# A change to a kernel

A Trainium2 kernel in raw Bass. Each change is traced through the code before it is run; then its result is given, and at the end why.

## The inputs

From the reference program:

~~~python
D_MODEL = 1024
BATCH = 1
SEQ = 1024
DEPTH = 2
DEC_BATCH = 8
DEC_SEQ = 1
PAST_LEN = 4096
PAGE_SIZE = 128
N_META = 16
N_A_LAYERS = DEPTH // 2
N_B_LAYERS = DEPTH - N_A_LAYERS
POOL_WINDOWS = (2, 4, 8, 16)
N_POOL_GROUPS = len(POOL_WINDOWS)
POOL_GROUP = D_MODEL // N_POOL_GROUPS
POOL_HIST = max(POOL_WINDOWS) - 1
N_HEADS = 8
QK_NOPE = 128
QK_ROPE = 64
V_HEAD = 128
Q_LORA = 384
KV_LORA = 256
ROPE_THETA = 10000.0
D_FF = -(-8 * D_MODEL // (3 * 256)) * 256
ALPHA = (2 * DEPTH) ** 0.25
BETA = (8 * DEPTH) ** -0.25
Q_BLOCK = 128
LN_EPS = 1e-5
RMS_EPS = 1e-6
SM_SCALE = (QK_NOPE + QK_ROPE) ** -0.5
kernel_name = "yoco_pool_mla_decoder_step"
_drawn_inputs = setup_inputs
def setup_inputs(seed: int = 0) -> dict:
    key = jax.random.key(seed)
    ks = jax.random.split(key, 24)
    n_pages = PAST_LEN // PAGE_SIZE
    n_used = DEC_BATCH * n_pages
    n_pool_pages = n_used + n_used // 4
    def nrm(k, shape, scale):
        return jax.random.normal(k, shape, jnp.float32) * scale
    page_table = jax.random.permutation(ks[5], n_pool_pages)[:n_used].reshape(DEC_BATCH, n_pages).astype(jnp.int32)
    return {
        'x_prompt': nrm(ks[0], (BATCH, SEQ, D_MODEL), 1.0),
        'x_sample': nrm(ks[1], (DEC_BATCH, DEC_SEQ, D_MODEL), 1.0),
        'state_pool': nrm(ks[2], (N_A_LAYERS, DEC_BATCH, POOL_HIST, D_MODEL), 1.0),
        'cache_ckv': nrm(ks[3], (n_pool_pages, PAGE_SIZE, KV_LORA), 1.0),
        'cache_kpe': nrm(ks[4], (n_pool_pages, PAGE_SIZE, QK_ROPE), 1.0),
        'page_table': page_table,
        'meta_tokens': nrm(ks[6], (N_META, D_MODEL), 1.0),
        'ln_g': 1.0 + nrm(ks[7], (DEPTH, 2, D_MODEL), 0.01),
        'ln_b': nrm(ks[8], (DEPTH, 2, D_MODEL), 0.01),
        'pool_w': nrm(ks[9], (N_A_LAYERS, N_POOL_GROUPS, POOL_GROUP, POOL_GROUP), POOL_GROUP ** -0.5 * BETA),
        'pool_scale': 1.0 + nrm(ks[10], (N_A_LAYERS, D_MODEL), 0.1),
        'w_gate': nrm(ks[11], (DEPTH, D_MODEL, D_FF), D_MODEL ** -0.5),
        'w_up': nrm(ks[12], (DEPTH, D_MODEL, D_FF), D_MODEL ** -0.5),
        'w_down': nrm(ks[13], (DEPTH, D_FF, D_MODEL), D_FF ** -0.5 * BETA),
        'wq_a': nrm(ks[14], (N_B_LAYERS, D_MODEL, Q_LORA), D_MODEL ** -0.5),
        'q_norm': 1.0 + nrm(ks[15], (N_B_LAYERS, Q_LORA), 0.01),
        'wq_b': nrm(ks[16], (N_B_LAYERS, Q_LORA, N_HEADS * (QK_NOPE + QK_ROPE)), Q_LORA ** -0.5),
        'wo': nrm(ks[17], (N_B_LAYERS, N_HEADS * V_HEAD, D_MODEL), (N_HEADS * V_HEAD) ** -0.5 * BETA),
        'wkv_a': nrm(ks[18], (D_MODEL, KV_LORA + QK_ROPE), D_MODEL ** -0.5),
        'kv_norm': 1.0 + nrm(ks[19], (KV_LORA,), 0.01),
        'wkv_b': nrm(ks[20], (KV_LORA, N_HEADS, QK_NOPE + V_HEAD), KV_LORA ** -0.5),
    }
def setup_inputs(seed=0):
    import zlib
    import numpy as np
    out = dict(_drawn_inputs(seed))
    spreads = {}
    factors = {'cache_ckv': 5.899,
     'cache_kpe': 8.0,
     'ln_g': 2.744,
     'ln_b': 2.685,
     'q_norm': 8.0,
     'kv_norm': 5.781}
    for name, (base, spread) in spreads.items():
        noise = np.random.default_rng([zlib.crc32(name.encode()), seed]).standard_normal(out[name].shape)
        drawn = base * np.exp(spread * noise) if base else spread * noise
        out[name] = __import__('jax').numpy.asarray(drawn.astype(out[name].dtype))
    for name, factor in factors.items():
        out[name] = (out[name] * factor).astype(out[name].dtype)
    return out
~~~

## The kernel

This version passes the check below. Parts that the changes do not touch are left out, as marked.

~~~python
from contextlib import ExitStack
import numpy as np
import concourse.bass as bass
from concourse import mybir
from concourse.alu_op_type import AluOpType as ALU
F32 = mybir.dt.float32
F32R = mybir.dt.float32r
I32 = mybir.dt.int32
ACT = mybir.ActivationFunctionType
AX = mybir.AxisListType
P = 128
BANK = 512
# ... lines 13 to 19 left out
def rope_angles(pos, half):
    inv = (ROPE_THETA ** (-np.arange(half) / half)).astype(np.float32)
    ang = (np.asarray(pos, np.float32)[:, None] * inv[None, :]).astype(np.float32).astype(np.float64)
    return np.cos(ang).astype(np.float32), np.sin(ang).astype(np.float32)
# ... lines 24 to 36 left out
def kept_constants(n_heads, n_samples, past, half, scale):
# ... lines 38 to 55 left out
    cos, sin = rope_angles([past], half)
    two = np.stack([np.tile(cos[0], 4), np.tile(np.concatenate([-sin[0], sin[0]]), 2)], 1)
# ... lines 58 to 84 left out
def rope_rows(seq, ns, nm, past, half):
    tiles = seq // P
    out = np.zeros((P, tiles + 1, 4 * half), np.float32)
    cos, sin = rope_angles(nm + np.arange(seq), half)
    all4 = np.concatenate([cos, cos, -sin, sin], 1)
    out[:, :tiles] = all4.reshape(tiles, P, 4 * half).transpose(1, 0, 2)
    cos, sin = rope_angles([past] * ns + list(range(nm)), half)
    out[:ns + nm, tiles] = np.concatenate([cos, cos, -sin, sin], 1)
    return out.reshape(P, -1)
def rope_columns(seq, nm, half, scale):
    cos, sin = rope_angles(nm + np.arange(seq), half)
    c = np.tile((cos * np.float32(scale)).T, (4, 1))
# ... lines 97 to 99 left out
class Sems:
    STAGES = ("mix", "ffn0", "att", "ffn1")
    def __init__(self, ctx, nc, tiles, steps):
# ... lines 103 to 105 left out
        every.update({n: 2 * tiles + 1 for n in ("turned", "turned_hi", "turned_lo")})
        every.update(gain_in=32, norm_steps=7 * rows + 2, unit_done=2 * rows, unit_taken=2 * rows)
# ... lines 108 to 113 left out
    def shared(self, name):
# ... lines 115 to 117 left out
        before = self.STAGES[:self.STAGES.index(stage)]
        return rest, sum(self.totals[b].get(rest, 0) for b in before)
# ... lines 120 to 127 left out
    def __init__(self, eng, sem, base=0):
        self.eng, self.sem, self.base, self.n = eng, sem, base, 0
# ... lines 130 to 135 left out
def hi_part(act, hi, src, scale=1.0):
    return act.activation(hi, src, ACT.Copy, scale=scale)
def lo_part(dve, lo, src, hi, scale=None):
    if scale is None:
        return dve.tensor_tensor(lo, src, hi.bitcast(F32), ALU.subtract)
    return dve.scalar_tensor_tensor(out=lo, in0=src, scalar=scale, in1=hi.bitcast(F32),
                                    op0=ALU.mult, op1=ALU.subtract)
# ... lines 143 to 171 left out
def dve_add_unit(dve, k, ph, u, t, e, nt, scaled, chain):
# ... lines 173 to 175 left out
    ps = k.ps[:, unit_bank(2 * t + e), :]
    def add(part):
        if scaled:
            return dve.scalar_tensor_tensor(out=row, in0=row, scalar=ALPHA, in1=part, op0=ALU.mult, op1=ALU.add)
# ... lines 180 to 202 left out
def newton_rsqrt(dve, r, root, var_eps, tmp, chain):
    chain.link(dve.reciprocal(r, root))
    chain.link(dve.tensor_scalar(tmp, var_eps, r, r, ALU.mult, ALU.mult))
    chain.link(dve.tensor_scalar(tmp, tmp, -0.5, 1.5, ALU.mult, ALU.add))
    chain.link(dve.tensor_scalar(r, r, tmp, None, ALU.mult))
def dve_row_scale(dve, k, ph, t, nt, chain):
# ... lines 209 to 213 left out
    dve.tensor_scalar(k.shift[0:n, col], k.mean_var[0:n, t, 0:1], k.scale[0:n, col], -1.0,
                      ALU.mult, ALU.mult).then_inc(k.s[ph + "_scale"], 1)
# ... lines 216 to 221 left out
def pool_gain_bias(pool, k, ph, t, nt):
# ... lines 223 to 227 left out
    pool.tensor_tensor(row, row, k.gain[0:n, :], ALU.mult).then_inc(k.s[ph + "_gained"], 1)
# ... lines 229 to 263 left out
        src = k.ps[:, turn_bank(k, t, 0), 0:k.kc * nt].rearrange("p (j n) -> p j n", j=k.kc)
# ... lines 265 to 270 left out
    for n, src, hi, _ in turned_parts(k, ph, t, nt):
# ... lines 272 to 274 left out
    for n, src, hi, lo in turned_parts(k, ph, t, nt):
        dve.wait_ge(*k.s.at(ph + "_turned_hi", n + 1))
        lo_part(dve, lo, src, hi).then_inc(k.s[ph + "_turned_lo"], 1)
def pe_norm_stage(pe, k, ph, nt, units, turn, between=None):
    for step in range(k.tiles + 4):
        if step <= k.tiles:
            units(step)
        if between is not None:
# ... lines 283 to 285 left out
def act_norm_stage(act, k, ph, nt, turn, extra=None):
    for step in range(k.tiles + 4):
        if extra is not None:
# ... lines 289 to 295 left out
def dve_norm_stage(dve, k, ph, nt, turn, scaled, unit0=0, extra=None):
    chain = Chain(dve, *k.s.at(ph + "_norm_steps", 0))
    for step in range(k.tiles + 5):
        if turn and 4 <= step:
            dve_turned_lo(dve, k, ph, step - 4, nt)
        if extra is not None:
# ... lines 302 to 335 left out
def mixer_fold_gain(eng, k):
    chain = Chain(eng, k.s["pool_fold_steps"])
    eng.wait_ge(k.s["pool_w_in"], 32)
    for h in range(2):
        ins = eng.tensor_tensor(k.pool_raw[:, h:k.kc:2, :], k.pool_raw[:, h:k.kc:2, :],
                                k.pool_gain[:, :].rearrange("p (g e) -> p g e", g=4), ALU.mult)
# ... lines 342 to 353 left out
def mixer_pe(pe, k):
# ... lines 355 to 381 left out
    def unit(t, e):
        u = 2 * t + e
        if u == 0:
            pe.wait_ge(s["pool_w_lo"], 2)
        pe.wait_ge(s["pooled_lo"], 2 * t + 1 + e)
        pe_unit_free(pe, k, "mix", u)
        for g in (2 * e, 2 * e + 1):
            cols = slice((g % 2) * 256, (g % 2 + 1) * 256)
            for h in range(2):
                kc = 2 * g + h
                w = (k.pool_hi[:, kc, :], k.pool_lo[:, kc, :])
                if t < k.tiles:
                    mm = product(pe, k.ps[:, unit_bank(u), cols],
                                 (k.pooled_hi[:, t % 2, kc, :], k.pooled_lo[:, t % 2, kc, :]), w, h == 0, h == 1)
                else:
                    mm = product_tail(pe, k.ps[0:LO + nt, unit_bank(u), cols], k.pooled_tail[:, kc, 0:LO + nt],
                                      w, h == 0, h == 1)
        mm.then_inc(s["mix_unit_done"], 1)
    pool_half(0, 0)
    pool_half(0, 1)
    def units(t):
        for e in range(2):
            if t < k.tiles:
                pool_half(t + 1, e)
            unit(t, e)
# ... lines 407 to 410 left out
        src = k.ps[:, POOLED_BANKS[half], :].rearrange("p (j n) -> p j n", j=4)
        return (src, k.pooled_hi[:, t % 2, 4 * half:4 * half + 4, :], k.pooled_lo[:, t % 2, 4 * half:4 * half + 4, :])
    src = k.ps[:, POOLED_BANKS[half], 0:4 * nt].rearrange("p (j n) -> p j n", j=4)
# ... lines 414 to 460 left out
class Ffn:
# ... lines 462 to 485 left out
    def steps_of(self, eng, body, last):
# ... lines 487 to 492 left out
        last()
# ... lines 494 to 503 left out
    def sp(self, sp):
# ... lines 505 to 520 left out
        def body(st, par):
            if isinstance(st, int) and st == 0:
                plan = [("g", 0), ("g", 1), ("g", 2)]
            elif isinstance(st, int) and st == self.steps - 1:
# ... lines 525 to 559 left out
    def weights(self, eng, st, chunk_slot, act):
        first = isinstance(st, int) and st == 0
        last = isinstance(st, int) and st == self.steps - 1
# ... lines 563 to 568 left out
        elif not last:
            self.split_gate_up(eng, st, 4, 2 * st + 2, 0, act)
    def gate_up(self, pe, st, slot, p):
        k, ps = self.k, self.k.ps
# ... lines 573 to 590 left out
    def pe(self, pe):
        k, nt, ps = self.k, self.nt, self.k.ps
# ... lines 593 to 619 left out
        last = self.steps - 1
        self.steps_of(pe, body, lambda: pe_norm_stage(pe, k, self.ph, nt, lambda t: down(last, last % 2, t),
                                                      self.layer == 0, self.latent_products(pe)))
    def act(self, act):
# ... lines 624 to 640 left out
        def body(st, par):
# ... lines 642 to 648 left out
            if isinstance(st, int) and st == 0:
                for t in range(k.tiles + 1):
                    row = rows_of(k, t, nt)
                    act.wait_ge(*k.s.at(self.x_ph + "_turned", 17))
                    act.activation(row, row, ACT.Copy, scale=ALPHA).then_inc(self.s("x_scaled"), 1)
        def last():
            self.split_down(act, self.steps - 1, 4, self.steps - 1, True)
            act_norm_stage(act, k, self.ph, nt, self.layer == 0, lambda step: self.latent_weights(act, step, True))
        self.steps_of(act, body, last)
    def dve(self, dve):
        k, nt = self.k, self.nt
        def mul(st, slot, p):
# ... lines 661 to 666 left out
            dve.tensor_tensor(k.hidden[:, g % 2, 0:b - a], k.silu[:, g % 2, 0:b - a], k.ps[:, 2 * (g % 2) + 1, 0:b - a],
                              ALU.mult).then_inc(self.s("h_mul"), 1)
# ... lines 669 to 688 left out
        def last():
# ... lines 690 to 692 left out
        self.steps_of(dve, body, last)
# ... lines 694 to 754 left out
def latent_unit(pe, k, u):
# ... lines 756 to 765 left out
    bank = unit_bank(u)
    for kc in range(k.kc):
        hi, lo = k.lat_w(4 * (u // half) + kc // 2)
        wt = (hi[:, kc % 2, :], lo[:, kc % 2, :])
        if t < k.tiles:
            rows = slice(t * P, (t + 1) * P)
            mm = product(pe, k.ps[:, bank, 0:w], (k.xt_hi[:, kc, rows], k.xt_lo[:, kc, rows]), wt,
                         kc == 0, kc == k.kc - 1)
        else:
            mm = product_tail(pe, k.ps[0:LO + nt, bank, 0:w], k.xt_tail[:, kc, 0:LO + nt], wt,
# ... lines 776 to 799 left out
    ps = k.ps[:, u % 4, 0:LAT_BLOCKS * n].rearrange("p (b n) -> p b n", b=LAT_BLOCKS)
# ... lines 801 to 835 left out
def latent_dve(dve, k):
# ... lines 837 to 841 left out
        ps = k.ps[:, unit_bank(u), 0:w]
# ... lines 843 to 850 left out
    def finish(u):
# ... lines 852 to 860 left out
        chain.link(dve.tensor_scalar(k.lat_var[0:n, col], k.lat_ss[0:n, col], 1.0 / rms, RMS_EPS, ALU.mult, ALU.add))
        newton_rsqrt(dve, k.lat_scale[0:n, col], k.lat_root[0:n, col], k.lat_var[0:n, col], k.lat_newton[0:n, col], chain)
        ins = dve.scalar_tensor_tensor(out=out[:, 0:rms], in0=x[:, 0:rms], scalar=k.lat_scale[0:n, col],
                                       in1=gain[0:n, 0:rms], op0=ALU.mult, op1=ALU.mult)
# ... lines 865 to 869 left out
        ins = dve.tensor_tensor(out[:, r:r + 2 * h], x[:, r:r + 2 * h], table[:, 0:2 * h], ALU.mult)
        dve.tensor_tensor(k.rope_tmp[0:n, 0:h], x[:, r + h:r + 2 * h], table[:, 2 * h:3 * h], ALU.mult)
        chain.link(dve.tensor_tensor(k.rope_tmp[0:n, h:2 * h], x[:, r:r + h], table[:, 3 * h:4 * h], ALU.mult))
        chain.link(dve.tensor_tensor(out[:, r:r + 2 * h], out[:, r:r + 2 * h], k.rope_tmp[0:n, 0:2 * h], ALU.add))
        dve.tensor_copy(out[:, r + 2 * h:r + 4 * h], out[:, r:r + 2 * h]).then_inc(s["lat_ready"], 1)
    def lo(u):
        dve.wait_ge(s["lat_hi"], u + 1)
        src, hi, lo, sample = latent_parts(k, u)
        if sample is not None:
# ... lines 879 to 889 left out
            finish(step - 1)
        if step >= 4:
            lo(step - 4)
def latent_pool(pool, k):
    pool.wait_ge(*k.s.at("ffn0_unit_done", 18 * k.ffn[0].steps))
    end = k.nm + k.seq
    for part in range(2):
        pool.memset(k.lat[:, part, 0:LAT_BLOCKS, end:k.keys].bitcast(F32), 0.0).then_inc(k.s["lat_pads"], 1)
def values_slot(h):
    return h % 3
# ... lines 900 to 929 stand in the diff
def score_pieces(k, i):
    w = k.nm + P * (i + 1)
    n = -(-w // BANK)
    if w % n:
        w = k.keys
    return n, w // n
def fills_of(i):
    blocks = [(b, b) for b in range(i + 2)]
    if i % 2:
        blocks[-1] = (i + 1, EXTRA_SLOT)
    return [blocks[a:a + 4] for a in range(0, len(blocks), 4)]
def runs_of(fill):
    runs = []
    for place, (b, slot) in enumerate(fill):
        if runs and runs[-1][1] + runs[-1][2] == slot:
            runs[-1][2] += 1
        else:
            runs.append([place, slot, 1])
# ... lines 948 to 953 left out
def heads_sp(sp, k):
# ... lines 955 to 991 left out
    sp.wait_ge(s["sq_taken"], 6 * (k.heads // 2))
def split_own(eng, k, h, act):
    s = k.s
    for n, (raw, parts) in enumerate(((k.wn_raw(h), k.wn), (k.wk_raw(h), k.wk))):
        if act:
            if n == 0:
                eng.wait_ge(*s.at("lat_raw_in%d" % (h % 2), 32 + 32 * (h // 2 + 1)))
                if h:
                    last = max(v for u, v in k.unit_no.items() if u[0] in ("qn", "kn") and u[1] == h - 1)
                    eng.wait_ge(s["hd_unit_done"], last + 1)
# ... lines 1002 to 1005 left out
def split_rotary(eng, k, j, act):
    s = k.s
    if act:
        eng.wait_ge(s["lat_raw_in%d" % (2 + j % 2)], 32 + 32 * (j // 2 + 1))
        if j:
            eng.wait_ge(s["hd_unit_done"], k.unit_no["qp", j - 1, 1] + 1)
        hi_part(eng, k.wr[:, 0], k.wr_raw(j)).then_inc(s["wr_hi"], 1)
    else:
        eng.wait_ge(s["wr_hi"], j + 1)
        lo_part(eng, k.wr[:, 1], k.wr_raw(j), k.wr[:, 0]).then_inc(s["wr_lo"], 1)
def split_values(eng, k, j, act):
    s = k.s
    if act:
        eng.wait_ge(s["wv_in"], 32 * (j + 1))
        if j:
            eng.wait_ge(s["hd_unit_done"], k.unit_no["v", j - 1, 4] + 1)
        hi_part(eng, k.wv[:, 0], k.wv_raw).then_inc(s["wv_hi"], 1)
    else:
# ... lines 1024 to 1031 stand in the diff
            split_values(eng, k, h // 2 + 1, act)
def unit_out(k, kind, h, t, bank):
    if kind == "qn":
        cols = slice(t * BANK, (t + 1) * BANK)
        return k.ps[:, bank, :], k.qn[:, h % 2, 0, cols], k.qn[:, h % 2, 1, cols]
    w = k.keys // 3
    cols = slice(t * w, (t + 1) * w)
    return k.ps[:, bank, 0:w], k.kn[:, h % 2, 0, cols], k.kn[:, h % 2, 1, cols]
def values_parts(k, j, t, bank):
    out = k.ps[:, bank, :].rearrange("p (b h e) -> p b h e", b=2, h=2)
    for h in range(2):
# ... lines 1043 to 1051 left out
def heads_pe(pe, k):
# ... lines 1053 to 1055 left out
    def unit(kind, h, t, bank):
        out = k.ps[:, bank, :]
        if kind in ("qp", "qn"):
            if kind == "qp":
                pe.wait_ge(s["wr_lo"], h + 1)
            else:
                pe.wait_ge(s["own_w_lo"], 2 * h + 1)
            cols = slice(k.nm + t * BANK, k.nm + (t + 1) * BANK)
            w = k.wr if kind == "qp" else k.wn
            for c in range(3):
                mm = product(pe, out, [w[:, p, c, :] for p in range(2)], (k.lat[:, 0, 3 + c, cols], k.lat[:, 1, 3 + c, cols]),
                             c == 0, c == 2)
        elif kind == "kn":
            pe.wait_ge(s["own_w_lo"], 2 * h + 2)
            w0 = k.keys // 3
            cols = slice(t * w0, (t + 1) * w0)
            for c in range(2):
                mm = product(pe, out[:, 0:w0], [k.wk[:, p, c, :] for p in range(2)],
                             (k.lat[:, 0, c, cols], k.lat[:, 1, c, cols]), c == 0, c == 1)
        else:
            pe.wait_ge(s["wv_lo"], h + 1)
            for b in range(2 * t, min(2 * t + 2, 9)):
                cols = slice(0, P) if b == 0 else slice(k.nm + (b - 1) * P, k.nm + b * P)
                for c in range(2):
                    mm = product(pe, out[:, 256 * (b % 2):256 * (b % 2) + 256],
                                 (k.lat[:, 0, c, cols], k.lat[:, 1, c, cols]), [k.wv[:, p, c, :] for p in range(2)],
                                 c == 0, c == 1)
# ... lines 1083 to 1123 stand in the diff
        for c in range(3):
            pe.matmul(out[:, 16:24], k.wr_raw(j)[:, c, :], k.lat_s[:, 3 + c, :], start=c == 0, stop=c == 2)
        for h in range(2):
            for c in range(2):
                mm = pe.transpose(k.ps[:, 2, (2 * h + c) * P:(2 * h + c + 1) * P], k.wk_raw(2 * j + h)[:, c, :], k.ident)
        mm.then_inc(s["sq_done"], 1)
    def sample_latent_queries(j):
        pe.wait_ge(s["sq_taken"], 6 * j + 1)
        pe.wait_ge(s["sq_copied"], 5 * j + 5)
        for h in range(2):
            for c in range(2):
                m = 2 * h + c
                mm = pe.matmul(k.ps[:, 2, 8 * m:8 * m + 8], k.key_w[:, m, :], k.sq_nope[:, h, :], start=True, stop=True)
        mm.then_inc(s["sq_done"], 1)
    def scores(h, i):
        m = 8 * h + i
        if m == 0:
            pe.wait_ge(s["hd_unit_lo"], len(PROLOGUE))
        if i == 0:
            pe.wait_ge(s["hd_unit_lo"], max(k.unit_no["qn", h, 0], k.unit_no["kn", h, 0]) + 1)
            pe.wait_ge(s["qp_lo"], 2 * h + 2)
        if i == 2:
# ... lines 1146 to 1166 stand in the diff
        q = slice(i * P, (i + 1) * P)
        qn, kn, qp = k.qn[:, h % 2], k.kn[:, h % 2], k.qp[:, h % 2, q]
        for p in range(pieces):
            out = k.ps[:, SCORE_BANKS[i % 2] + p, 0:w]
            cols = slice(p * w, (p + 1) * w)
            product(pe, out, (qn[:, 0, q], qn[:, 1, q]), (kn[:, 0, cols], kn[:, 1, cols]), True, False)
            pe.matmul(out, qp, k.lat[:, 0, 2, cols], start=False, stop=False)
            mm = pe.matmul(out, qp, k.lat[:, 1, 2, cols], start=False, stop=True)
        mm.then_inc(s["s_done"], 1)
    def turn(m, f):
        i = m % 8
# ... lines 1178 to 1180 left out
        if f == 0:
            pe.wait_ge(s["p_ready"], m + 1)
            if m == 1:
                pe.wait_ge(s["hd_unit_lo"], len(PROLOGUE))
        g = FILLS_BEFORE[m] + f
        if g >= 2:
            pe.wait_ge(s["pt_lo"], RUNS_BEFORE[g - 1])
        for place, (b, slot) in enumerate(fills[f]):
            c0 = 0 if b == 0 else k.nm + (b - 1) * P
            mm = pe.transpose(k.ps[:, 5 + g % 2, place * P:(place + 1) * P], k.probs[:, m % 2, c0:c0 + P], k.ident)
        mm.then_inc(s["filled"], 1)
    def values(g):
        h, gp = g // 4, g % 4
        j, m = h // 2, 2 * g + 1
        fills = fills_of(m % 8)
        last_from = 4 * (len(fills) - 1)
        pe.wait_ge(s["pt_lo"], RUNS_BEFORE[FILLS_BEFORE[m + 1] - 1])
# ... lines 1198 to 1203 stand in the diff
        for n, (b, slot) in enumerate(slots):
            if n == last_from:
                pe.wait_ge(s["pt_lo"], RUNS_BEFORE[FILLS_BEFORE[m + 1]])
            mm = product(pe, out, (v[:, 0, b, :], v[:, 1, b, :]), (k.pt[:, 0, slot, :], k.pt[:, 1, slot, :]),
                         n == 0, n == len(slots) - 1)
        mm.then_inc(s["pv_done"], 1)
    for u in PROLOGUE:
        n = k.unit_no[u[:3]]
        if n >= 6:
            pe.wait_ge(s["hd_unit_lo"], n - 5)
        unit(*u)
    for m in range(8 * k.heads + 3):
# ... lines 1216 to 1241 stand in the diff
            if h:
                act.wait_ge(s["qp_steps"], 4 * (h - 1) + 2 * t + 2)
            for a in range(4):
                b = a ^ 1
                act.activation(k.swapped[t][32 * a:32 * a + 32, :], k.ps[32 * b:32 * b + 32, bank, :], ACT.Copy)\
                   .then_inc(s["swapped"], 1)
            return
        if kind == "v":
            for src, hi, _ in values_parts(k, h, t, bank):
                hi_part(act, hi, src).then_inc(s["v_hi"], 1)
            return
        src, hi, _ = unit_out(k, kind, h, t, bank)
        hi_part(act, hi, src, k.sm_scale if kind == "qn" else 1.0).then_inc(s["hd_unit_hi"], 1)
    def rotary_query(h):
        half = h % 2
        if h >= 2:
            act.wait_ge(s["s_done"], 8 * (h - 1))
        for t in range(2):
            cols = slice(t * BANK, (t + 1) * BANK)
            rows = slice(64 * half, 64 * half + 64)
            act.wait_ge(s["qp_steps"], 4 * (h // 2) + 2 * t + 2)
            hi_part(act, k.qp[rows, half, cols], k.rotated[rows, t, :]).then_inc(s["qp_hi"], 1)
    def sample_queries(j):
# ... lines 1265 to 1271 stand in the diff
        i = m % 8
        pieces, w = score_pieces(k, i)
        act.wait_ge(s["max_done"], m + 1)
        if m >= 2:
            act.wait_ge(s["filled"], FILLS_BEFORE[m - 1])
        act.activation(k.probs[:, m % 2, 0:pieces * w].rearrange("p (c w) -> p c w", c=pieces),
                       k.ps[:, SCORE_BANKS[i % 2]:SCORE_BANKS[i % 2] + pieces, 0:w], ACT.Exp,
                       bias=k.neg_max[:, m % 2:m % 2 + 1], scale=1.0,
                       accum_out=k.row_sum[:, m % 2:m % 2 + 1]).then_inc(s["exp_done"], 1)
    def turned(m, f):
        fills = fills_of(m % 8)
        if f >= len(fills):
            return
        if f == 0 and m % 2 == 0 and m:
            act.wait_ge(s["pv_done"], m // 2)
        g = FILLS_BEFORE[m] + f
        act.wait_ge(s["filled"], g + 1)
        for place, slot, count in runs_of(fills[f]):
            src, hi, _ = turned_view(k, g, m, place, slot, count)
            hi_part(act, hi, src).then_inc(s["pt_hi"], 1)
    def out(g):
        h, gp = g // 4, g % 4
        act.wait_ge(s["pv_done"], g + 1)
        act.activation(k.ot[:, h, gp * 256:(gp + 1) * 256], k.ps[:, 7, 0:256], ACT.Copy).then_inc(s["o_copied"], 1)
    act.wait_ge(s["spilled"], 16)
    act.wait_ge(s["lat_lo"], latent_tasks(k))
    act.wait_ge(s["extra_zero"], 8)
    split_rotary(act, k, 0, True)
    split_own(act, k, 0, True)
    split_values(act, k, 0, True)
    for u in PROLOGUE:
# ... lines 1303 to 1308 stand in the diff
        turns = 2 <= m < 8 * k.heads + 2
        if n == 1 and turns:
# ... lines 1311 to 1332 stand in the diff
    src = k.ps[:, 5 + g % 2, place * P:(place + count) * P].rearrange("p (b n) -> p b n", b=count)
    return src, k.pt[:, 0, slot:slot + count, cols], k.pt[:, 1, slot:slot + count, cols]
# ... lines 1335 to 1342 stand in the diff
            cols = slice(t * BANK, (t + 1) * BANK)
            dve.wait_ge(s["swapped"], 8 * h + 4 * t + 4)
            if h:
                dve.wait_ge(s["qp_hi"], 4 * h)
            rotated = k.rotated[:, t, :]
            dve.tensor_tensor(rotated, k.ps[:, bank, :], k.rope_cols[:, 0, cols], ALU.mult).then_inc(s["hd_unit_lo"], 1)
            dve.tensor_tensor(k.swapped[t], k.swapped[t], k.rope_cols[:, 1, cols], ALU.mult).then_inc(s["qp_steps"], 1)
            dve.wait_ge(s["hd_unit_lo"], number + 1)
            dve.wait_ge(s["qp_steps"], 4 * h + 2 * t + 1)
            dve.tensor_tensor(rotated, rotated, k.swapped[t], ALU.add).then_inc(s["qp_steps"], 1)
            return
        if kind == "v":
            before = value_ops_before(k, h, t)
            parts = list(values_parts(k, h, t, bank))
            dve.wait_ge(s["v_hi"], before + len(parts))
            for n, (src, hi, lo) in enumerate(parts):
                lo_part(dve, lo, src, hi).then_inc(s["v_lo"], 1)
            dve.wait_ge(s["v_lo"], before + len(parts))
            dve.sem_inc(s["hd_unit_lo"], 1)
            return
        src, hi, lo = unit_out(k, kind, h, t, bank)
        dve.wait_ge(s["hd_unit_hi"], operands_before(number))
        lo_part(dve, lo, src, hi, k.sm_scale if kind == "qn" else None).then_inc(s["hd_unit_lo"], 1)
    def operands_before(number):
        return sum(v <= number for u, v in k.unit_no.items() if u[0] in ("qn", "kn"))
    def rotary_query(h):
        half = h % 2
        rows, others = slice(64 * half, 64 * half + 64), slice(64 - 64 * half, 128 - 64 * half)
        for t in range(2):
            cols = slice(t * BANK, (t + 1) * BANK)
            dve.wait_ge(s["qp_hi"], 2 * h + t + 1)
# ... lines 1374 to 1385 stand in the diff
        for h in range(2):
            for half in range(2):
                dve.tensor_copy(k.sq_pe_of(j, h, half), k.sq_rotated[64 * h:64 * h + 64, :]).then_inc(s["sq_taken"], 1)
    def sample_latent_queries(j):
        dve.wait_ge(s["sq_done"], 2 * j + 2)
        dve.tensor_copy(k.sq_lat_of(j), k.ps[:, 2, 0:32].rearrange("p (h m b) -> p h m b", h=2, m=2)).then_inc(s["sq_taken"], 1)
    def row_max(m):
        i = m % 8
        pieces, w = score_pieces(k, i)
        b0 = SCORE_BANKS[i % 2]
        dve.wait_ge(s["s_done"], m + 1)
        masked = pieces * w - (k.nm + P * i)
        o = KEPT.at["mask"][0]
        last = k.ps[:, b0 + pieces - 1, w - masked:w]
        dve.tensor_tensor(last, last, k.kept[:, o:o + masked], ALU.add).then_inc(s["masked"], 1)
        dve.wait_ge(s["masked"], m + 1)
        dve.tensor_reduce(k.neg_max[:, m % 2:m % 2 + 1], k.ps[:, b0:b0 + pieces, 0:w], AX.XY, ALU.max, negate=True)\
           .then_inc(s["max_done"], 1)
    def normalise(m):
        pieces, w = score_pieces(k, m % 8)
        dve.wait_ge(s["exp_done"], m + 1)
        dve.reciprocal(k.row_inv[:, m % 2:m % 2 + 1], k.row_sum[:, m % 2:m % 2 + 1]).then_inc(s["inv"], 1)
        dve.wait_ge(s["inv"], m + 1)
        p = k.probs[:, m % 2, 0:pieces * w]
        dve.tensor_scalar(p, p, k.row_inv[:, m % 2:m % 2 + 1], None, ALU.mult).then_inc(s["p_ready"], 1)
    def turned(m, f):
        fills = fills_of(m % 8)
        if f >= len(fills):
            return
        g = FILLS_BEFORE[m] + f
        dve.wait_ge(s["pt_hi"], RUNS_BEFORE[g + 1])
        for place, slot, count in runs_of(fills[f]):
            src, hi, lo = turned_view(k, g, m, place, slot, count)
            lo_part(dve, lo, src, hi).then_inc(s["pt_lo"], 1)
    dve.wait_ge(s["cols_in"], 16)
    dve.wait_ge(s["extra_zero"], 8)
    for u in PROLOGUE:
        unit(u)
        if u[:3] == ("kn", 0, 0):
            rotary_query(0)
# ... lines 1426 to 1450 stand in the diff
        pool.memset(k.pt[:, part, EXTRA_SLOT, 0:P].bitcast(F32), 0.0).then_inc(k.s["extra_zero"], 1)
        for slot in range(3):
            pool.memset(k.v[:, part, slot, 0, :].bitcast(F32), 0.0).then_inc(k.s["extra_zero"], 1)
# ... lines 1454 to 1459 stand in the diff
            split_times(pool, k, h, n, False)
CHUNKS = 8
BAND, BAND_HI, BAND_LO = 184, 56, 120
KEY_BANKS = (0, 1, 2, 7)
SCORE_BANK, VALUE_BANK, SMALL_BANK, PROB_BANK, TAIL_BANK = 3, 4, 5, 6, 7
def page_index_dve(dve, k):
    o = KEPT.at["row_in_block"][0]
    dve.wait_ge(k.s["pages_in"], 16)
    dve.wait_ge(k.s["kept_in"], 16)
    for q in range(4):
        rows = slice(32 * q, 32 * q + 32)
        dve.tensor_scalar(k.block[rows, :], k.pages[rows, q::4], float(32), k.kept[rows, o:o + 1], ALU.mult, ALU.add)\
# ... lines 1472 to 1504 left out
def decode_sp(sp, k):
# ... lines 1506 to 1508 left out
    sp.wait_ge(s["hd_unit_done"], len(k.unit_no))
# ... lines 1510 to 1518 left out
def decode_pool(pool, k):
# ... lines 1520 to 1525 left out
    pool.wait_ge(s["sq_taken"], 6 * (k.heads // 2))
# ... lines 1527 to 1541 left out
        for src, dst in ((ckv, k.cache_raw(c % 4)[:, 0:1024]), (kpe, k.cache_raw(c % 4)[:, 1024:1280])):
# ... lines 1543 to 1549 left out
def key_part(k, u_c, m):
    w = 256 if m == 2 else 512
    bank = KEY_BANKS[(3 * u_c + m) % 4]
    return k.ps[:, bank, 0:w], k.key_t[:, 0, m * 512:m * 512 + w], k.key_t[:, 1, m * 512:m * 512 + w]
# ... lines 1554 to 1556 left out
def decode_pe(pe, k):
# ... lines 1558 to 1571 left out
    def scores(b, c):
# ... lines 1573 to 1579 left out
        for m in range(3):
# ... lines 1581 to 1585 left out
            else:
                for par in range(2):
                    part = out.rearrange("p (m a n) -> p m a n", m=2, a=2)[:, :, par, :]
                    for x in (hi, lo):
                        mm = pe.matmul(part, k.band_q[:, 2 + par, win], x.rearrange("p (m n) -> p m n", m=2),
                                       start=False, stop=c == CHUNKS - 1 and par == 1 and x is lo)
# ... lines 1592 to 1604 left out
    def new_scores():
        pe.wait_ge(s["sq_taken"], 6 * (k.heads // 2))
        pe.wait_ge(s["exp_done"], 8 * k.heads)
        pe.wait_ge(s["pt_lo"], RUNS_BEFORE[FILLS_BEFORE[8 * k.heads]])
        pe.wait_ge(s["o_copied"], 4 * k.heads)
# ... lines 1610 to 1657 left out
    def step(b, par, c, keys, sc, va):
# ... lines 1659 to 1662 left out
        if sc:
            if c == 0:
                scores(b - 1, CHUNKS - 1)
            elif keys:
# ... lines 1667 to 1685 left out
def decode_act(act, k):
    s = k.s
    def step(b, par, c, keys, sc, va):
# ... lines 1689 to 1710 left out
        if c == 0 and softmax_of(b):
            act.wait_ge(s["kt_used"], 3 * CHUNKS * b)
            act.activation(k.scores_s, k.ps[0:64, SCORE_BANK, :], ACT.Copy).then_inc(s["ds_steps"], 1)
# ... lines 1714 to 1730 left out
    act.wait_ge(s["o_copied"], 4 * k.heads)
    act.wait_ge(s["band_zero"], 3)
    act.wait_ge(s["sq_taken"], 6 * (k.heads // 2))
    decode_steps(act, step)
def decode_dve(dve, k):
    s = k.s
    def step(b, par, c, keys, sc, va):
# ... lines 1738 to 1768 left out
        if c == 1 and softmax_of(b):
            dve.wait_ge(s["small"], 1 + 3 * (b - 1) + 2)
            dve.tensor_scalar(k.neg_m, k.ps[0:64, SMALL_BANK, 64:65], -1.0, None, ALU.mult).then_inc(s["neg_taken"], 1)
# ... lines 1772 to 1776 left out
        if c == 2 and output_of(b):
# ... lines 1778 to 1790 left out
            dve.tensor_scalar(rows, rows, k.sum_inv, None, ALU.mult).then_inc(s["out_norm"], 1)
# ... lines 1792 to 1810 left out
    src = k.ps[:, TAIL_BANK, 0:64].rearrange("p (h b) -> p h b", h=k.heads)
# ... lines 1812 to 1871 left out
def trunk(nc, k):
# ... lines 1873 to 1876 left out
    k.rank, k.rope, k.heads = k.kv_norm.shape[0], k.cache_kpe.shape[2], k.wkv_b.shape[1]
    k.kv_w, k.q_w = k.rank + k.rope, k.wq_a.shape[2]
    k.head_q, k.head_kv = k.wq_b.shape[2] // k.heads, k.wkv_b.shape[2]
    k.sm_scale = float(k.head_q ** -0.5)
# ... lines 1881 to 1883 left out
    with ExitStack() as ctx:
# ... lines 1885 to 1888 left out
        split = sb("split", [P, R_SIZE + k.kc * TW], F32R)
        plain = sb("plain", [P, 18224], F32)
        k.ps = ctx.enter_context(nc.psum_tensor("ps", [P, 8, BANK], F32))
# ... lines 1892 to 1897 left out
        k.split, k.plain, k.cut = split, plain, cut
# ... lines 1899 to 1956 left out
        k.qp, k.qn, k.kn = take(2, k.seq), take(2, 2, k.seq), take(2, 2, k.keys)
# ... lines 1958 to 1960 left out
        k.unit_no = unit_numbers(k)
# ... lines 1962 to 1965 left out
        k.key_w = cut(plain, 8192 + 2560, 4, P)
        k.sq_nope = cut(plain, M2 + 24, 2, 8)
        k.sq_swapped, k.sq_rotated = cut(plain, M2 + 40, 8), cut(plain, M2 + 48, 8)
# ... lines 1969 to 1973 left out
        k.sq_lat_of = lambda j: plain[:, bass.ds(QL + 64 * j, 64)].rearrange("p (h m b) -> p h m b", h=2, m=4)[:, :, 0:2, :]
# ... lines 1975 to 2074 left out
    heads = a["wkv_b"].shape[1]
# ... lines 2076 to 2101 left out
~~~

## The check

Each version is built for the chip and then run in the instruction-level simulator with its race detector on. The run must end, and the outputs must be finite and agree with the reference within bounds. A version can fail by a data race, a semaphore race, a deadlock, NaN or inf, wrong values, a read of memory that it has not written, or a refusal by the build. The simulator fills memory that was never written with NaN and refuses most reads of bytes that still belong to an earlier tile. The race detector takes semaphore waits and drains, with what follows from them, as order. Queue order serves between TensorE's matmuls and transposes, except in the row-tile case below; on another engine it does not order a compute instruction's write after an earlier compute instruction's read, whatever the distance. It also counts as data races, when nothing orders them, two engines on one PSUM bank and 32-partition quadrant, reads included; two matmuls from different row tiles of one tiling mode into one bank and quadrant; and two Pool instructions in which different Q7 cores both read or both write the same 16 partitions, the cores being counted from each operand's start partition. A wait on an engine's compute instruction covers its earlier compute instructions. Most reads of SBUF or PSUM bytes last written under another tensor's name are refused, padding included.

## Change 1, to the kernel above

~~~diff
--- before.py
+++ after.py
@@ -900,30 +900,27 @@
 PROLOGUE = [("qp", 0, 0, 0), ("qp", 0, 1, 1), ("qn", 0, 0, 2), ("kn", 0, 0, 3), ("v", 0, 0, 4), ("qn", 0, 1, 6),
             ("kn", 0, 1, 0), ("v", 0, 1, 1), ("kn", 0, 2, 2), ("v", 0, 2, 3), ("v", 0, 3, 4), ("v", 0, 4, 6)]
 EARLY, MID, LATE = 0, 1, 2
-FOR_ODD = {(1, MID): ("kn", 0, 4), (2, LATE): ("qn", 0, 4), (3, MID): ("kn", 2, 4), (3, LATE): ("kn", 1, 2),
-           (4, LATE): ("qn", 1, 2), (5, LATE): ("qp", 0, 2), (6, EARLY): ("qp", 1, 2)}
-FOR_EVEN = {(1, MID): ("kn", 0, 4), (1, LATE): ("qn", 0, 2), (2, EARLY): ("v", 0, 1), (3, EARLY): ("qn", 1, 4),
-            (3, LATE): ("kn", 1, 2), (4, LATE): ("v", 1, 2), (5, EARLY): ("v", 2, 2), (5, LATE): ("v", 3, 2),
-            (6, EARLY): ("kn", 2, 2)}
-def unit_at(k, h, n, place):
+FOR_ODD = {(1, MID): [("kn", 0, 4)], (1, LATE): [("qp", 0, 1), ("qn", 0, 2)], (2, LATE): [("qp", 1, 4)],
+           (3, LATE): [("qn", 1, 2)], (4, EARLY): [("kn", 1, 2)], (4, LATE): [("kn", 2, 2)]}
+FOR_EVEN = {(1, MID): [("kn", 0, 4)], (1, LATE): [("qn", 0, 2), ("v", 0, 1)], (2, LATE): [("kn", 1, 4)],
+            (3, EARLY): [("v", 1, 4)], (3, LATE): [("qn", 1, 2)], (4, LATE): [("v", 2, 2)], (5, LATE): [("v", 3, 2)],
+            (6, EARLY): [("kn", 2, 2)]}
+def units_at(k, h, n, place):
     if h >= k.heads:
-        return None
+        return []
     if (n, place) == (0, LATE) and h and h % 2 == 0:
-        return ("v", h // 2, 4, 4)
+        return [("v", h // 2, 4, 4)]
     if h == k.heads - 1:
-        return None
+        return []
     if h % 2 == 0:
-        kind, t, bank = FOR_ODD.get((n, place), (None, 0, 0))
-        if kind == "qp":
-            return (kind, h // 2 + 1, t, bank) if h + 2 < k.heads else None
-        return (kind, h + 1, t, bank) if kind else None
-    kind, t, bank = FOR_EVEN.get((n, place), (None, 0, 0))
-    return (kind, (h + 1) // 2 if kind == "v" else h + 1, t, bank) if kind else None
+        return [(kind, h // 2 + 1 if kind == "qp" else h + 1, t, bank) for kind, t, bank in FOR_ODD.get((n, place), [])
+                if kind != "qp" or h + 2 < k.heads]
+    return [(kind, (h + 1) // 2 if kind == "v" else h + 1, t, bank) for kind, t, bank in FOR_EVEN.get((n, place), [])]
 def unit_numbers(k):
     order = [u[:3] for u in PROLOGUE]
     for h in range(k.heads):
         for n in range(8):
-            order += [unit_at(k, h, n, place)[:3] for place in (EARLY, MID, LATE) if unit_at(k, h, n, place)]
+            order += [u[:3] for place in (EARLY, MID, LATE) for u in units_at(k, h, n, place)]
     return {u: i for i, u in enumerate(order)}
 SCORE_BANKS = (3, 0)
 EXTRA_SLOT = 8
@@ -1024,8 +1021,8 @@
         eng.wait_ge(s["wv_hi"], j + 1)
         lo_part(eng, k.wv[:, 1], k.wv_raw, k.wv[:, 0]).then_inc(s["wv_lo"], 1)
 def split_times(eng, k, h, n, act):
-    if n == 2 and h % 2 == 0 and h + 2 < k.heads:
-        split_rotary(eng, k, h // 2 + 1, act)
+    if n == 5 and h % 2 and h + 3 < k.heads:
+        split_rotary(eng, k, h // 2 + 2, act)
     if n == 7 and h + 2 < k.heads:
         split_own(eng, k, h + 2, act)
         if h % 2 == 0:
@@ -1083,41 +1080,40 @@
         mm.then_inc(s["hd_unit_done"], 1)
     def bank_left_by(h, kind, owner, t):
         pe.wait_ge(s["hd_unit_lo"], k.unit_no[kind, owner, t] + 1)
-    def placed_unit(h, n, place):
-        u = unit_at(k, h, n, place)
-        if u is None:
-            return
-        kind, owner, t, bank = u
-        if h % 2 == 0:
-            if (kind, t) == ("qn", 0):
-                bank_left_by(h, "kn", owner, 0)
-            elif (kind, t) == ("kn", 2):
-                bank_left_by(h, "qn", owner, 0)
-            elif (kind, t) == ("kn", 1):
-                pe.wait_ge(s["sq_taken"], 6 * (h // 2) + 6)
-            elif (kind, t) == ("qn", 1):
-                bank_left_by(h, "kn", owner, 1)
-            elif (kind, t) == ("qp", 0):
-                bank_left_by(h, "qn", h + 1, 1)
-            elif (kind, t) == ("qp", 1):
-                bank_left_by(h, "qp", owner, 0)
-            elif (kind, t) == ("kn", 0) and h:
-                bank_left_by(h, "v", h // 2, 4)
-        else:
-            pair = (h + 1) // 2
-            if (kind, t) == ("qn", 1):
-                bank_left_by(h, "kn", owner, 0)
-            elif (kind, t) == ("kn", 1):
-                bank_left_by(h, "qn", owner, 0)
-            elif (kind, t) == ("v", 1):
-                bank_left_by(h, "kn", h + 1, 1)
-            elif kind == "v" and t in (2, 3):
-                bank_left_by(h, "v", pair, t - 1)
-            elif (kind, t) == ("kn", 2):
-                bank_left_by(h, "v", pair, 3)
-        unit(*u)
+    def placed_units(h, n, place):
+        for u in units_at(k, h, n, place):
+            kind, owner, t, bank = u
+            if h % 2 == 0:
+                if (kind, t) == ("kn", 0) and h:
+                    bank_left_by(h, "v", h // 2, 4)
+                elif (kind, t) == ("qp", 1):
+                    bank_left_by(h, "kn", h + 1, 0)
+                elif (kind, t) == ("qn", 1):
+                    bank_left_by(h, "qn", owner, 0)
+                elif (kind, t) == ("kn", 1):
+                    bank_left_by(h, "qn", owner, 1)
+                elif (kind, t) == ("kn", 2):
+                    bank_left_by(h, "kn", owner, 1)
+            else:
+                pair = (h + 1) // 2
+                if (kind, t) == ("kn", 1):
+                    bank_left_by(h, "kn", owner, 0)
+                elif (kind, t) == ("v", 1):
+                    bank_left_by(h, "kn", h + 1, 1)
+                elif (kind, t) == ("qn", 1):
+                    bank_left_by(h, "qn", owner, 0)
+                elif (kind, t) == ("v", 2):
+                    bank_left_by(h, "qn", h + 1, 1)
+                elif (kind, t) == ("v", 3):
+                    bank_left_by(h, "v", pair, 2)
+                elif (kind, t) == ("kn", 2):
+                    bank_left_by(h, "v", pair, 3)
+            unit(*u)
     def sample_queries(j):
-        out = k.ps[:, 1, :]
+        pe.wait_ge(s["o_copied"], 8 * j + 1)
+        if 2 * j + 1 < k.heads:
+            bank_left_by(2 * j, "kn", 2 * j + 1, 2)
+        out = k.ps[:, 7, 256:]
         for h in range(2):
             for c in range(3):
                 pe.matmul(out[:, 8 * h:8 * h + 8], k.wn_raw(2 * j + h)[:, c, :], k.lat_s[:, 3 + c, :], start=c == 0, stop=c == 2)
@@ -1146,21 +1142,21 @@
             pe.wait_ge(s["hd_unit_lo"], k.unit_no["kn", h, 1] + 1)
         if i == 3 and h + 1 < k.heads and h % 2:
             pe.wait_ge(s["hd_unit_lo"], k.unit_no["v", (h + 1) // 2, 0] + 1)
-        if i == 3 and h % 2 == 0:
-            pe.wait_ge(s["sq_steps"], 3 * (h // 2) + 2)
+        if i == 3 and h % 2 == 0 and h + 2 < k.heads:
+            pe.wait_ge(s["hd_unit_lo"], k.unit_no["qp", h // 2 + 1, 0] + 1)
         if i == 4:
             pe.wait_ge(s["hd_unit_lo"], k.unit_no["qn", h, 1] + 1)
-            if h + 1 < k.heads:
-                pe.wait_ge(s["hd_unit_lo"], k.unit_no[("qn", h + 1, 1) if h % 2 else ("kn", h + 1, 2)] + 1)
+            if h % 2 and h + 1 < k.heads:
+                pe.wait_ge(s["hd_unit_lo"], k.unit_no["v", (h + 1) // 2, 1] + 1)
+            if h % 2 == 0:
+                last = ("qp", h // 2 + 1, 1) if h + 2 < k.heads else ("kn", h + 1, 0)
+                pe.wait_ge(s["hd_unit_lo"], k.unit_no[last] + 1)
         if i == 5:
             pe.wait_ge(s["hd_unit_lo"], k.unit_no["kn", h, 2] + 1)
-        if i == 7 and h + 1 < k.heads:
-            if h % 2:
-                pe.wait_ge(s["hd_unit_lo"], k.unit_no["kn", h + 1, 2] + 1)
-            elif h + 2 < k.heads:
-                pe.wait_ge(s["hd_unit_lo"], k.unit_no["qp", h // 2 + 1, 1] + 1)
-            else:
-                pe.wait_ge(s["hd_unit_lo"], k.unit_no["qn", h + 1, 1] + 1)
+        if i == 7 and h % 2 == 0:
+            pe.wait_ge(s["sq_taken"], 6 * (h // 2) + 6)
+        if i == 7 and h % 2 and h + 1 < k.heads:
+            pe.wait_ge(s["hd_unit_lo"], k.unit_no["kn", h + 1, 2] + 1)
         if m >= 2:
             pe.wait_ge(s["exp_done"], m - 1)
         pieces, w = score_pieces(k, i)
@@ -1198,6 +1194,8 @@
         pe.wait_ge(s["v_lo"], value_ops_before(k, j, gp + 2 if gp < 3 else 5))
         if g:
             pe.wait_ge(s["o_copied"], g)
+        if h % 2 == 0 and gp == 1:
+            pe.wait_ge(s["sq_steps"], 3 * (h // 2) + 2)
         out = k.ps[:, 7, 0:256]
         v = k.v[:, :, values_slot(h)]
         slots = [(b, b) for b in range(2 * gp + 2)] + [(2 * gp + 2, EXTRA_SLOT)]
@@ -1216,26 +1214,24 @@
         h, n = m // 8, m % 8
         if h < k.heads:
             scores(h, n)
-            if h % 2 == 0 and n == 3:
-                sample_latent_queries(h // 2)
-        placed_unit(h, n, EARLY)
+        placed_units(h, n, EARLY)
         if n % 2 == 0 and m >= 4:
             values((m - 4) // 2)
         if 2 <= m < 8 * k.heads + 2:
             turn(m - 2, 0)
             turn(m - 2, 1)
-        placed_unit(h, n, MID)
+        placed_units(h, n, MID)
         if 2 <= m < 8 * k.heads + 2:
             turn(m - 2, 2)
-        placed_unit(h, n, LATE)
-        if h < k.heads and h % 2 == 0 and n == 1:
+        placed_units(h, n, LATE)
+        if h < k.heads and h % 2 == 0 and n == 5:
             sample_queries(h // 2)
+        if h < k.heads and h % 2 == 0 and n == 6:
+            sample_latent_queries(h // 2)
     pe.wait_ge(s["o_copied"], 4 * k.heads)
 def heads_act(act, k):
     s = k.s
     def unit(u):
-        if u is None:
-            return
         kind, h, t, bank = u
         act.wait_ge(s["hd_unit_done"], k.unit_no[u[:3]] + 1)
         if kind == "qp":
@@ -1265,7 +1261,7 @@
         act.wait_ge(s["sq_done"], 2 * j + 1)
         for a in range(4):
             b = a ^ 1
-            act.activation(k.sq_swapped[32 * a:32 * a + 32, :], k.ps[32 * b:32 * b + 32, 1, 16:24], ACT.Copy)\
+            act.activation(k.sq_swapped[32 * a:32 * a + 32, :], k.ps[32 * b:32 * b + 32, 7, 272:280], ACT.Copy)\
                .then_inc(s["sq_copied"], 1)
         act.activation(k.key_w.rearrange("p m n -> p (m n)"), k.ps[:, 2, :], ACT.Copy).then_inc(s["sq_copied"], 1)
     def exp(m):
@@ -1303,6 +1299,7 @@
         unit(u)
         if u[:3] == ("kn", 0, 0):
             rotary_query(0)
+    split_rotary(act, k, 1, True)
     split_own(act, k, 1, True)
     for m in range(8 * k.heads + 3):
         h, n = m // 8, m % 8
@@ -1311,22 +1308,25 @@
             turned(m - 2, 0)
         if h < k.heads:
             exp(m)
-        unit(unit_at(k, h, n, EARLY))
+        for u in units_at(k, h, n, EARLY):
+            unit(u)
         if n % 2 == 0 and m >= 4:
             out((m - 4) // 2)
         if turns:
             if n != 1:
                 turned(m - 2, 0)
             turned(m - 2, 1)
-        unit(unit_at(k, h, n, MID))
+        for u in units_at(k, h, n, MID):
+            unit(u)
         if turns:
             turned(m - 2, 2)
-        unit(unit_at(k, h, n, LATE))
+        if h + 1 < k.heads and n == 0:
+            rotary_query(h + 1)
+        for u in units_at(k, h, n, LATE):
+            unit(u)
         if h < k.heads:
-            if n == 1 and h % 2 == 0:
+            if n == 5 and h % 2 == 0:
                 sample_queries(h // 2)
-            if n == 1 and h + 1 < k.heads:
-                rotary_query(h + 1)
             split_times(act, k, h, n, True)
 def turned_view(k, g, m, place, slot, count):
     cols = slice((m % 2) * P, (m % 2 + 1) * P)
@@ -1335,8 +1335,6 @@
 def heads_dve(dve, k):
     s = k.s
     def unit(u):
-        if u is None:
-            return
         kind, h, t, bank = u
         number = k.unit_no[u[:3]]
         if kind == "qp":
@@ -1374,12 +1372,12 @@
             lo_part(dve, k.qp[others, half, cols], k.rotated[rows, t, :], k.qp[rows, half, cols]).then_inc(s["qp_lo"], 1)
     def sample_queries(j):
         dve.wait_ge(s["sq_copied"], 5 * j + 4)
-        src = k.ps[:, 1, 0:16].rearrange("p (h b) -> p h b", h=2)
+        src = k.ps[:, 7, 256:272].rearrange("p (h b) -> p h b", h=2)
         dve.tensor_scalar(k.sq_nope, src, k.sm_scale, None, ALU.mult).then_inc(s["sq_taken"], 1)
         o = KEPT.at["rope_sample"][0]
         cos, sin = k.kept[:, o:o + 1], k.kept[:, o + 1:o + 2]
         dve.tensor_scalar(k.sq_swapped, k.sq_swapped, sin, k.sm_scale, ALU.mult, ALU.mult).then_inc(s["sq_steps"], 1)
-        dve.tensor_scalar(k.sq_rotated, k.ps[:, 1, 16:24], cos, k.sm_scale, ALU.mult, ALU.mult).then_inc(s["sq_steps"], 1)
+        dve.tensor_scalar(k.sq_rotated, k.ps[:, 7, 272:280], cos, k.sm_scale, ALU.mult, ALU.mult).then_inc(s["sq_steps"], 1)
         dve.wait_ge(s["sq_steps"], 3 * j + 2)
         dve.tensor_tensor(k.sq_rotated, k.sq_rotated, k.sq_swapped, ALU.add).then_inc(s["sq_steps"], 1)
         dve.wait_ge(s["sq_steps"], 3 * j + 3)
@@ -1426,25 +1424,27 @@
     for m in range(8 * k.heads + 2):
         h, n = m // 8, m % 8
         turns = m >= 2
+        if 1 <= m <= 8 * k.heads:
+            normalise(m - 1)
         if h < k.heads:
             row_max(m)
-        if h < k.heads and h % 2 == 0 and n == 3:
-            sample_latent_queries(h // 2)
-        unit(unit_at(k, h, n, EARLY))
+        for u in units_at(k, h, n, EARLY):
+            unit(u)
         if turns:
             turned(m - 2, 0)
             turned(m - 2, 1)
-        if 1 <= m <= 8 * k.heads:
-            normalise(m - 1)
-        unit(unit_at(k, h, n, MID))
+        for u in units_at(k, h, n, MID):
+            unit(u)
         if turns:
             turned(m - 2, 2)
-        unit(unit_at(k, h, n, LATE))
-        if h < k.heads and n == 1:
-            if h % 2 == 0:
-                sample_queries(h // 2)
-            if h + 1 < k.heads:
-                rotary_query(h + 1)
+        if h + 1 < k.heads and n == 0:
+            rotary_query(h + 1)
+        for u in units_at(k, h, n, LATE):
+            unit(u)
+        if h < k.heads and h % 2 == 0 and n == 5:
+            sample_queries(h // 2)
+        if h < k.heads and h % 2 == 0 and n == 6:
+            sample_latent_queries(h // 2)
 def heads_pool(pool, k):
     pool.wait_ge(k.s["lat_unit_done"], latent_tasks(k))
     for part in range(2):
@@ -1454,6 +1454,7 @@
     split_rotary(pool, k, 0, False)
     split_own(pool, k, 0, False)
     split_values(pool, k, 0, False)
+    split_rotary(pool, k, 1, False)
     split_own(pool, k, 1, False)
     for h in range(k.heads):
         for n in range(8):
~~~

### Trace

1. The hunks, in order.
 - Unit tables: each place now holds a list. Even heads: kn0 in bank 4, qp0 in bank 1 and qn0 in bank 2 at n=1, qp1 in bank 4 at n=2, qn1 in bank 2 at n=3, kn1 and kn2 in bank 2 at n=4. Odd heads: kn0 in bank 4, qn0 in bank 2 and v0 in bank 1 at n=1, kn1 in bank 4 at n=2, v1 in bank 4 and qn1 in bank 2 at n=3, v2 in bank 2 at n=4, v3 in bank 2 at n=5, kn2 in bank 2 at (6, EARLY).
 - `split_times`: the rotary split moves to odd h, n=5. Split 1 goes to the prologue on ACT and Pool.
 - PE: `placed_units` waits, and `sample_queries` in bank 7 columns 256 to 279, at n=5. Latent queries are at n=6. There are new waits in `scores` and `values`.
 - ACT and DVE: sample reads move to bank 7, and `rotary_query(h+1)` moves to n=0.
 - DVE: `normalise(m-1)` goes ahead of `row_max(m)`.

2. PSUM, even heads. Score tiles use bank 3 (i=0,2), 3-4 (4,6), 0 (1), 0-1 (3,5) and 0-2 (7). At n=1, `scores` waited `exp_done >= 8h`, so tiles up to 8h-1 have left banks 1, 2 and 4. Bank 4: kn0 waits for v4, qp1 for kn0, and `scores` i=4 for qp1 (or for kn0 at h=6). Bank 1: i=3 waits for qp0, whose DVE reader had waited for `swapped`. Bank 2 runs qn0, qn1, kn1, kn2, sample transposes, latent queries, each behind a wait; i=7 waits `sq_taken >= 6j+6`. This closes.

3. PSUM, odd heads. Bank 4: kn0, kn1, v1, then i=4 waits for v1. Bank 1: v0, then i=3 waits for v0. Bank 2: qn0, qn1, v2, v3, kn2, then i=7 waits for kn2. The banks close.

4. Bank 7 sharing. Sample queries at n=5 wait `o_copied >= 8j+1`, covering group 8j of n=4. The next writer, group 8j+1 at n=6, waits `sq_steps >= 3j+2`. DVE issues that read after `sq_copied >= 5j+4`, so the ACT copies are covered, and so is the earlier `sq_nope` read. A first matmul there clears the whole bank's bits, but the value group is closed by then. Closed.

5. Rotary data. Does qp j overwrite `rotated` too soon? For j=1 at h=0, n=1, DVE waits `qp_hi >= 4`; queries 0 and 1 give four by n=0. For j=2 at h=2 the wait is 8, which queries 0 to 3 give. The DVE low-part reads are covered by `dve.wait_ge(s["masked"], m + 1)` in `row_max` of n=1, a wait on a later DVE instruction. Single buffer `k.wr`: split 1 waits for unit qp(0,1) done, split 2 at h=1 for qp(1,1), and each is ahead of its user. When SP loads `wr_raw(1)` stands in left-out lines.

6. `normalise` first. It waits `exp_done >= m` for exp(m-1), which ACT issues in trip m-1 after `row_max(m-1)`. Exp(m-1) needs the fills of tile m-3, issued by PE in trip m-1. For a three-fill tile at n=1, ACT does `turned(m-2, 0)` before exp, and DVE drains that fill in the same trip before reaching the next `normalise`. No cycle appears.

7. SBUF values buffer. `values_slot(h)` is h % 3. During odd h the units make the pair `(h + 1) // 2`, that is heads h+1 and h+2. At h=1 these are heads 2 and 3, with slots 2 and 0. Slot 0 still belongs to head 0. When does head 0 finish? PE runs `values((m - 4) // 2)` at even n; m=10 gives g=3, head 0, gp=3, reading `k.v[:, :, 0]` at blocks 0 to 8. So the last read is at h=1, n=2.

8. In the old order v0 was at (2, EARLY), also ahead of `values(3)` on PE. Was that already a race? ACT runs `exp(10)` before that unit, and it waits `act.wait_ge(s["filled"], FILLS_BEFORE[m - 1])` = `FILLS_BEFORE[9]`, which includes the fills of tile 8. PE issues those transposes in `turn(8, ...)` of trip 10, after `values(3)`. The wait therefore covers the value reads, and the old ACT write of v0 followed them. DVE's low part waits for `v_hi`, so it followed too.

9. Now v0 is at (1, LATE), trip m=9. ACT has run `exp(9)`, which waits only `FILLS_BEFORE[8]`: tiles up to 7, transposed in trip 9. `turned(7, 2)` adds the same `filled` counts. In `unit`, ACT then waits only `hd_unit_done` for v0, whose matmul PE issued in trip 9. `values(3)` comes in trip 10, so none of these waits reaches it. ACT then runs `hi_part(act, hi, src)` into pair 1's blocks 0 and 1, and DVE the low parts.

10. Could PE be ordered the other way, or held? `values(3)` waits `pt_lo` for tile 7 (DVE `turned(7, 2)`, before the LATE unit), `v_lo` counts of pair 0, and `o_copied >= 3` from `out(2)` in trip 8. `scores(1, 2)` waits `exp_done >= 9`, meaning exp(8), before the ACT write. The v0 `hd_unit_lo` wait is first met in `scores` i=3, trip 11. The write to slot 0 blocks 0 and 1 and the read by `values(3)` are unordered both ways. The body of `values_parts` is partly left out, but `values` for head 3 reads slot 0, so block 0/1 of head 3 must be written there by this unit.

11. Does a later unit share the fault? v1 at (3, EARLY) is issued on PE after `values(3)` of n=2; its `hd_unit_done` wait covers that read. v2, v3 and v4 are later still. Only v0 is exposed, at h=1, 3 and 5.

12. Weighing. Banks, rotary buffers and the loop order close on printed waits. Moving v0 one trip earlier loses the ordering that `filled` gave it. A data race in `k.v` between ACT (then DVE) writes and the TensorE reads of `values(3)` is expected first, in head 1. Stale or overwritten values could also follow, but the detector should meet the unordered pair whatever the timing.

Verdict before the run: it fails with a data race (chance of passing: 6 in 100).

### Result

The version failed with a data race.

~~~text
RaceCondition: Single-core race (core 0)
WRITE(split) without proper synchronization with prior op READ(split) which is PE instruction #5660, but this WRITE is only synchronized with PE instructions through #5653.
Prior Instruction I-4420 :  PE Matmult out=[dt.float32@ps_set+3584:[[4096, 128], [1, 256]]] in=[dt.float32r@split_set+22144:[[37952, 128], [1, 256]], dt.float32r@split_set+12928:[[37952, 128], [1, 128]]] start_tensor_calc=False stop_tensor_calc=False tile_size=(128, 128) tile_position=(0, 0) 
Current Instruction I-11710 : ACT Activation out=[dt.float32r@split_set+12928:[[37952, 16], [1, 128]]] in=[dt.float32@ps_set+640:[[4096, 16], [1, 128]], 0, 1, 0] func=ActivationFunctionType.Copy  update:S[v_hi]++1
~~~

## Trying a fix

Step 9 found it. PE #5660 is the read by `values(3)`, the ACT write into `split_set+12928` is v0's `hi_part`, and synchronization reaches only #5653. ACT must wait for head 2j-2's last group, `pv_done >= 8j-4`, which also covers the exposed heads of step 11.

~~~diff
--- before.py
+++ after.py
@@ -1244,4 +1244,6 @@
             return
         if kind == "v":
+            if t == 0 and h:
+                act.wait_ge(s["pv_done"], 8 * h - 4)
             for src, hi, _ in values_parts(k, h, t, bank):
                 hi_part(act, hi, src).then_inc(s["v_hi"], 1)
~~~

The wait puts v0's ACT writes after `values(3)`, `values(11)` and `values(19)`; DVE's low parts follow through `v_hi`. No cycle appears: those groups need only turns, output copies and operands that ACT and DVE issue before v0, and `scores` first needs v0 at i=3. Later `pv_done` increments follow the counted ones on PE. The remaining risk is SP's left-out loading order for `wr_raw(2)`, now split at h=1, n=5, and any later fault hidden by this one. Chance of passing: 79 in 100.

The patched version passed the check.

The pass bears out the cause, and the wait cures the race with every unit left in its new place. It gives up an overlap: ACT's conversion of v0 no longer runs beside `values(3)`, not even for the first head of the pair, whose slot that group does not read. The pass also meets the forecast's doubt about SP's loads, a guess at left-out lines. The exposure at h=3 and h=5 was never shown apart, and the patched version was not run on a chip.

## Why change 1 failed

The rule comes from the message and the code: a wait on a PE compute instruction covers that instruction and PE's earlier compute instructions, so a wait for v0's own matmuls cannot protect slot bytes that PE reads after them.

Before the change the protection was borrowed from the probability buffer: `exp(10)` waited for transposes that PE issues after the value group, and ACT converted v0 only then.

The Trainium skill ("Trainium Architecture — The Big Picture") calls unsynchronised concurrent access to the same memory a real hazard, so head 0 could read head 3's values on a chip (not run).

The trace in hindsight. Steps 7 to 9 decided it, and they hold. The message bears out step 10's conclusion: no wait reached that read. Step 10 inferred the written slot while part of `values_parts` was left out, and the shared address confirms it. Step 5 left the SP load of `wr_raw(1)` open; the patched version keeps those splits and ran to its end, so the load comes in time. Step 11 also puts the exposure at h=3 and h=5; the failing run stopped at one pair, so it does not show those.

To carry over. When a unit that refills a rotating buffer slot moves earlier in a software pipeline, find the slot's last reader by trip number and check that some wait ahead of the write, directly or through other engines, covers that reader or, where the reader is a compute instruction, a compute instruction issued after it on the reader's engine. The old place may have been protected by an unrelated wait, such as one for the probability buffer.
